# A change to a kernel

A Trainium2 kernel in raw Bass. Each change is traced through the code before it is run; then its result is given, and at the end why.

## The inputs

From the reference program:

~~~python
D_MODEL = 1024
BATCH = 1
SEQ = 512
DEPTH = 2
GRID_W = 64
CTX_LEN = 256
HEAD_DIM = 64
ATTN_DIM = D_MODEL // 2
N_Q_HEADS = ATTN_DIM // HEAD_DIM
N_KV_HEADS = N_Q_HEADS // 4
Q_PER_KV = N_Q_HEADS // N_KV_HEADS
KV_DIM = N_KV_HEADS * HEAD_DIM
GMLP_DIM = D_MODEL - ATTN_DIM
GMLP_GROUP_DIM = 128
N_GMLP_GROUPS = GMLP_DIM // GMLP_GROUP_DIM
CHUNK = 128
MIX_DIM = ATTN_DIM + GMLP_DIM
IN_DIM = ATTN_DIM + 2 * KV_DIM + 2 * GMLP_DIM
FF_DIM = 4 * D_MODEL
Q_BLOCK = 128
ROPE_THETA = 10000.0
EPS = 1e-6
N_MOD = 6
D_MIX = 1024
MLA_HEADS = 6
MLA_Q_RANK = 256
MLA_KV_RANK = 128
MLA_NOPE = 64
MLA_ROPE = 32
MLA_V = 64
POOL_WINDOWS = (2, 4, 8, 16)
POOL_GROUP = 64
POOL_WIDTH = POOL_GROUP * len(POOL_WINDOWS)
FOX_HEADS = 6
FOX_HEAD_DIM = 64
FOX_GATE_BIAS_INIT = 2.0
BLOCK_Q = 128
D_FF = 2816
IN_Q_A = MLA_Q_RANK
IN_KV_A = MLA_KV_RANK
IN_K_ROPE = MLA_ROPE
IN_POOL = POOL_WIDTH
IN_FOX_QKV = 3 * FOX_HEADS * FOX_HEAD_DIM
IN_FOX_F = FOX_HEADS
_drawn_inputs = setup_inputs
def setup_inputs(seed=0):
    out = dict(first_inputs(seed))
    for name, value in second_inputs(seed + 1).items():
        if name != "x":
            out[name + "_2"] = value
    return out
def setup_inputs(seed=0):
    import zlib
    import numpy as np
    out = dict(_drawn_inputs(seed))
    spreads = {}
    factors = {'ctx': 3.222,
     'norm1_g': 4.04,
     'q_norm_g': 8.0,
     'k_norm_g': 8.0,
     'gmlp_norm_g': 6.942,
     'b_spatial': 7.113,
     'norm2_g': 2.79,
     'ffn1_norm_2': 8.0,
     'mix_norm_2': 7.382,
     'q_a_norm_2': 8.0,
     'kv_a_norm_2': 21.626,
     'pool_scale_2': 8.0,
     'ffn2_norm_2': 8.0,
     'final_norm_2': 7.877}
    for name, (base, spread) in spreads.items():
        noise = np.random.default_rng([zlib.crc32(name.encode()), seed]).standard_normal(out[name].shape)
        drawn = base * np.exp(spread * noise) if base else spread * noise
        out[name] = __import__('jax').numpy.asarray(drawn.astype(out[name].dtype))
    for name, factor in factors.items():
        out[name] = (out[name] * factor).astype(out[name].dtype)
    return out
~~~

## The kernel

This version passes the check below. Parts that the changes do not touch are left out, as marked.

~~~python
import math
import numpy as np
import concourse.bass as bass
from concourse import mybir
F32 = mybir.dt.float32
F32R = mybir.dt.float32r
ALU = mybir.AluOpType
ACT = mybir.ActivationFunctionType
AX = mybir.AxisListType
P = 128
D = 1024
KD = D // P
T = 512
C = 256
# ... lines 15 to 17 left out
L = 2
# ... lines 19 to 25 left out
WMAX = FG * P
# ... lines 27 to 32 left out
K_IDENT, K_AVG_D, K_AVG256, K_AVG128, K_AVG64, K_ROT64, K_ROTM, K_MASK = [i * P for i in range(8)]
# ... lines 34 to 71 left out
        for half in range(2):
# ... lines 73 to 77 left out
R_N1, R_N2, R_GM, R_F1, R_MX, R_F2, R_FIN, R_QA, R_KVA, R_PS, R_C, R_QK, R_FB = (
    0, 16, 32, 40, 56, 72, 88, 96, 100, 102, 106, 122, 126)
def build_program(nc, a, out):
    from contextlib import ExitStack
    ctx = ExitStack()
    with ctx:
        slab = ctx.enter_context(nc.sbuf_tensor("slab", [P, 53120], F32))
        at = [nc.sbuf_base - 53120 * 4]
        def place(name, shape, dt=F32, offset=None):
            size = 4 * int(np.prod(shape[1:]))
            where = at[0] if offset is None else offset
            t = nc.alloc_sbuf_tensor_at(name, shape, dt, offset=where)
            if offset is None:
                at[0] += -(-size // 32) * 32
                assert at[0] <= base0 + 53120 * 4, name
            return t
        base0 = at[0]
        x_lat = place("x_lat", [P, KD, T])
        x_ctx = place("x_ctx", [P, KD, C])
        hh_lat = place("hh_lat", [P, KD, T], F32R)
        hl_lat = place("hl_lat", [P, KD, T], F32R)
        ctx0 = at[0]
        hh_ctx = place("hh_ctx", [P, KD, C], F32R)
        hl_ctx = place("hl_ctx", [P, KD, C], F32R)
        ctx_scr = place("ctx_scr", [P, 2 * KD * C], F32, ctx0)
        mid0 = at[0]
# ... lines 104 to 109 left out
        scr = place("scr", [P, 12288], F32, mid0)
# ... lines 111 to 120 left out
        w_hi_sb = place("w_hi_sb", [P, 2, WMAX], F32R)
        w_lo_sb = place("w_lo_sb", [P, 2, WMAX], F32R)
        konst = place("konst", [P, 8 * P])
        rope = place("rope", [P, 2, T])
        pool_k = place("pool_k", [P, 34])
        pc = place("pc", [P, P])
        bmod = place("bmod", [P, 96])
# ... lines 128 to 134 stand in the diff
        grs = place("grs", [P, 12, 1])
        gmu = place("gmu", [P, 12, 1])
        rq = place("rq", [P, 6, 8])
# ... lines 138 to 149 left out
        marks = place("marks", [P, 8])
        ps = ctx.enter_context(nc.psum_tensor("ps", [P, 8 * BANK], F32))
        ident = konst[:, K_IDENT:K_IDENT + P]
        def bank(b, n=BANK):
            return ps[:, b * BANK:b * BANK + n]
# ... lines 155 to 163 left out
        W = {"lat": T, "ctx": C}
# ... lines 165 to 176 left out
        S = {n: ctx.enter_context(nc.semaphore(n)) for n in names + dma_names}
        w_loaded = [S["w_loaded0"], S["w_loaded1"]]
        mod_loaded = [S[f"mod_loaded{i}"] for i in range(4)]
        fd_loaded = [S[f"fd_loaded{i}"] for i in range(3)]
        stages = []
# ... lines 182 to 185 left out
        class Stage:
            def __init__(self, kind, counts, chunks=0, **spec):
# ... lines 188 to 191 left out
                for n, k in counts.items():
                    totals[n] += k
                stages.append(self)
            def __getattr__(self, n):
                return self.spec[n]
# ... lines 197 to 203 stand in the diff
                               h_lo=KD * len(sets)), sets=sets, a_col=a_col, b_col=b_col, to_h=to_h, block2=block2, compact=compact)
        def col(r):
            return lambda s, m: pc[:, r + m:r + m + 1]
# ... lines 207 to 210 left out
        for l in range(L):
            both = ("lat", "ctx")
            more = both if l < L - 1 else ("lat",)
# ... lines 214 to 249 left out
        lat = ("lat",)
        for l in range(L):
            def half(s, m):
# ... lines 253 to 302 left out
        MB = 512
# ... lines 304 to 317 left out
        for st in stages:
# ... lines 319 to 342 left out
        def feed_acc(n, c):
            if n < 4:
                a0 = 10240 + 1024 * (n % 2) + MB * c
                return scr[:, a0:a0 + MB]
            a0 = 8192 + 1024 * (n % 2) + MB * c
            return z[:, a0:a0 + MB]
        def tile_ds(i):
# ... lines 350 to 358 stand in the diff
        Z1_TILES = (4, 5, 10, 11, 12, 13, 6, 7, 8, 9, 0, 1, 2, 3)
        ws_raw = scr[:, 7424:7936].rearrange("p (g q) -> p g q", g=4)
        ws_t = scr[:, 7936:8448].rearrange("p (g q) -> p g q", g=4)
        ws_bias = scr[:, 8448:8960].rearrange("p (g q) -> p g q", g=4)
        k_rs = {"lat": scr[:, 5888:6400], "ctx": scr[:, 6400:6656]}
# ... lines 364 to 408 left out
        norm_rs = {"lat": scr[:, 0:512], "ctx": scr[:, 512:768]}
        rs_diag = {"lat": scr[:, 0:512], "ctx": scr[:, 512:768]}
# ... lines 411 to 413 left out
        sq_sum = {"lat": z[:, 768:1280], "ctx": z[:, 1280:1536]}
# ... lines 415 to 425 left out
        def y_bank(t, half):
            return ((0, 1, 4, 5), (6, 7, 2, 3))[half][t]
        Y_SUMS = 384
        def late_square(st, s):
            return glu_up if st.block2 else sq_late[s]
        def running_sum(st, s):
            return sq_sum2 if st.block2 else sq_sum[s]
# ... lines 433 to 440 stand in the diff
                return C + T if st.s == "lat" else C
            return (qt + 1) * P
        def key_groups(st, qt):
# ... lines 444 to 569 left out
        with nc.Block() as block:
            @block.sync
            def _(sp):
                def load_chunk(st, c, slot, kt, src):
                    g = c + st.chunk0
                    sp.wait_ge(S["w_lo"], g - 1)
# ... lines 576 to 578 left out
                    sp.dma_start(dst, src).then_inc(w_loaded[slot], 16)
# ... lines 580 to 585 left out
                def load_pieces(st, c):
                    for n in feed_of.get((id(st), c), ()):
                        block, k0 = feed_pieces[n]
                        l, b = feed_blocks[block]
                        if n == 0:
                            sp.wait_ge(S["madd"], 1)
                        if n == 16:
                            ctx_att = [s for s in stages if s.kind == "attention"][0]
                            sp.wait_ge(S["q_los"], ctx_att.at("q_los", 8))
                        if n >= 3:
                            sp.wait_ge(S["fd_free"], n - 2)
                        sp.dma_start(feed_piece(n), a["w_mod"][l].rearrange("(k p) m -> p k m", p=P)[:, k0:k0 + 2, b * MB:(b + 1) * MB]
                                     ).then_inc(fd_loaded[n % 3], 16)
                def stream_fed(st, kt, src_of):
# ... lines 600 to 602 left out
                            load_pieces(st, c - 2)
                    load_pieces(st, st.chunks - 2)
                    load_pieces(st, st.chunks - 1)
                for st in stages:
# ... lines 607 to 614 stand in the diff
                        for t in range(CT):
# ... lines 616 to 627 stand in the diff
                                         ).then_inc(S["rope_loaded"], 16)
                        w = rows_of(a["w_in"][st.l], 0, KD)
                        for c in range(2 if st.l == 0 else 0, st.chunks):
                            load_chunk(st, c, c % 2, KD, w[:, :, Z1_TILES[c] * P:(Z1_TILES[c] + 1) * P])
                            if c == 3:
                                if st.chunk0:
                                    sp.wait_ge(S["chunk_done"], st.chunk0)
# ... lines 635 to 641 left out
                    elif st.kind == "linear_z2":
# ... lines 643 to 646 left out
                        for c in range(16):
                            if c == 4:
                                sp.wait_ge(S["chunk_done"], st.chunk0)
# ... lines 650 to 655 left out
                                for part in range(2):
                                    sp.dma_start(wkv_b[:, part, :, :], wkv[:, :, part, :]).then_inc(S["mla_loaded"], 16)
                            if c == 5:
                                sp.wait_ge(S["bd_zero"], st.mixer.at("bd_zero", 1))
# ... lines 660 to 663 left out
                            if c == 3:
                                load_chunk(st, c, 1, KD, w[:, :, 384:416])
                                raw = w_raw[:, 1, 0:KD * P].rearrange("p (k m) -> p k m", m=P)
                                for d0, s0, n in ((96, 400, 16), (112, 384, 16), (0, 1824, FOX_H)):
                                    sp.dma_start(raw[:, :, d0:d0 + n], w[:, :, s0:s0 + n]).then_inc(S["rf_loaded"], 16)
                            elif c == 15:
                                sp.wait_ge(S["w_lo"], st.chunk0 + c - 1)
                                sp.dma_start(w_raw[:, 1, 0:NULL_W], w[:, 0, 0:NULL_W]).then_inc(w_loaded[1], 16)
# ... lines 672 to 675 left out
                    elif st.kind == "linear_r":
                        w = a[st.src][st.l]
                        k0 = 0 if st.group is None else st.group * st.kt
# ... lines 679 to 695 left out
                    elif st.kind == "finish":
                        for t in range(TT):
                            sp.wait_ge(S["y_copied"], st.at("y_copied", t + 1))
# ... lines 699 to 703 left out
            def _(pe):
                def products(dst, wslot, kt, hi, lo, n, before=None, part=None):
                    for i in part or range(3 * kt):
# ... lines 707 to 709 left out
                        wh = w_hi_sb[:, wslot, k * P:(k + 1) * P]
                        wl = w_lo_sb[:, wslot, k * P:(k + 1) * P]
# ... lines 712 to 724 left out
                def product_pair(dsts, kt, hi, lo, n, before):
                    for k in range(kt):
                        before(k)
                        for s in range(2):
                            wh = w_hi_sb[:, s, k * P:(k + 1) * P]
                            wl = w_lo_sb[:, s, k * P:(k + 1) * P]
                            nc.tensor.matmul(dsts[s], wl, hi[:, k, 0:n], start=(k == 0), stop=False)
                            nc.tensor.matmul(dsts[s], wh, lo[:, k, 0:n], start=False, stop=False)
                            mm = nc.tensor.matmul(dsts[s], wh, hi[:, k, 0:n], start=False, stop=(k == kt - 1))
                            if k == kt - 1 and s == 0:
                                first = mm
                    return first, mm
# ... lines 737 to 782 left out
                def run_mixed(st, free):
                    with pe.Fori(1, st.chunks // 2) as i:
                        for s in range(2):
                            pe.wait_ge(S["w_lo"], i * 2 + (st.chunk0 + s + 1))
                            free(i * 2, s)
                            for k in range(KD):
                                dst = bank(2 + s)
                                wh = w_hi_sb[:, s, k * P:(k + 1) * P]
                                wl = w_lo_sb[:, s, k * P:(k + 1) * P]
# ... lines 792 to 828 left out
                def beside_units(st, u):
                    z2, mx = st.z2, st.mixer
                    c, part = chunk_of(u), u % PART
                    if c < len(Z2_TILES):
# ... lines 833 to 837 left out
                        if part == PART - 1:
                            mm.then_inc(S["chunk_done"], 1)
# ... lines 840 to 870 left out
                    if u == S_WIDE - 2:
                        pe.wait_ge(S["fox_vc"], mx.at("fox_vc", 3))
                        pe.wait_ge(S["w_lo"], z2.chunk0 + 16)
                        nc.tensor.matmul(bank(1)[0:NULL_W, 0:NULL_W], ident[:, 0:NULL_W], ident[:, 0:NULL_W],
                                         start=True, stop=True).then_inc(S["chunk_done"], 1)
# ... lines 876 to 887 left out
                for st in stages:
                    if st.kind == "setup":
# ... lines 890 to 893 left out
                        def turn_x(i0, i1):
                            for i in range(i0, i1):
                                if i >= 4:
                                    pe.wait_ge(S["x_copied"], i - 3)
                                for j in range(4):
                                    k = 4 * (i % 2) + j
                                    mm = nc.tensor.transpose(bank(i % 4)[:, j * P:(j + 1) * P],
                                                             z[:, (i // 2) * D + k * P:(i // 2) * D + (k + 1) * P], ident)
                                mm.then_inc(S["x_turned"], 1)
                        pe.wait_ge(S["x_loaded"], 16 * TT)
                        turn_x(0, 2 * TT)
                        pe.wait_ge(S["rows_loaded"], 16 * 18)
                        nc.tensor.transpose(bank(4, P), z[:, 6 * D:6 * D + P], ident)
# ... lines 907 to 923 stand in the diff
                            return mm
                        pe.wait_ge(S["silu_done"], 1)
# ... lines 926 to 946 stand in the diff
                                nc.tensor.matmul(bank(1), ident, konst[:, 0:512], start=True, stop=True)
                        if not st.compact:
                            norm_sum(st, up_banks)
                            continue
                        tiles = [(s, t) for s in st.sets for t in range(W[s] // P)]
                        if not feeds(linear[[x.chunk0 for x in linear].index(st.chunk0) - 1]):
                            idle_products(3)
                        pe.wait_ge(S["sumsq"], st.at("sumsq", 0))
                        for i, (s, t) in enumerate(tiles):
                            mm = nc.tensor.matmul(bank(0)[:, i:i + 1], sq_sum[s][:, t * P:(t + 1) * P],
# ... lines 957 to 959 left out
                        for i, (s, t) in enumerate(tiles):
                            pe.wait_ge(S["rs_diag"], st.at("rs_diag", i + 1))
                            mm = nc.tensor.matmul(rs_home(st, s)[:, t * P:(t + 1) * P], konst[:, K_AVG_D:K_AVG_D + P],
                                                  rs_diag[s][:, t * P:(t + 1) * P], start=True, stop=True)
                            if t == W[s] // P - 1:
                                mm.then_inc(S["rs_cast"], 1)
                        idle_products(2)
                    elif st.kind == "linear_z":
                        def free(c, s):
                            pe.wait_ge(S["z_taken"], c + (st.at("z_taken", 0) + s - 1))
                        def chunk(c, name):
                            hi, lo = h[name]
                            def before(k):
                                n = KD * (name == "ctx") + k + 1
                                pe.wait_ge(S["h_lo"], st.at("h_lo", n - 2 * KD))
# ... lines 975 to 989 left out
                        def q_squares(b, i0, i1):
                            for s in st.more:
                                for t in range(W[s] // P):
                                    for i in range(i0, i1):
                                        c0 = 8 * (t + TT * (s == "ctx")) + 2 * i
# ... lines 995 to 1006 stand in the diff
                            mm = chunk(c, name)
                            if name != (st.sets if c < 2 else st.more)[-1]:
                                continue
                            mm.then_inc(S["chunk_done"], 1)
# ... lines 1011 to 1032 left out
                            if c == 6:
                                if feeds(st):
                                    pe.wait_ge(S["madd"], 2)
# ... lines 1036 to 1042 left out
                            if c == 9:
                                pe.wait_ge(S["gm_t"], st.at("gm_t", 2))
                                g_turn(1)
                                if feeds(st):
                                    pe.wait_ge(S["madd"], 3)
                                    column_sums(2, 7)
                            if c in (11, 12, 13):
                                if c == 12:
                                    g_mix(1)
                                if c == 11 and feeds(st):
                                    pe.wait_ge(S["madd"], 4)
# ... lines 1054 to 1065 left out
                    elif st.kind == "linear_z2":
                        mx = st.mixer
                        def h_ready(k):
                            pe.wait_ge(S["h_lo"], st.at("h_lo", k + 1 - KD))
                        for c in range(Z2_AHEAD):
                            pe.wait_ge(S["w_lo"], st.chunk0 + c + 1)
                            pe.wait_ge(S["z_taken"], st.at("z_taken", c - 1))
                            products(bank(c % 2), c % 2, KD, hh_lat, hl_lat, T, h_ready if c == 0 else None
                                     ).then_inc(S["chunk_done"], 1)
# ... lines 1075 to 1111 left out
                    elif st.kind == "linear_glu":
                        def free(c, s):
                            n = "gate_taken" if s == 0 else "up_taken"
                            pe.wait_ge(S[n], c // 2 + st.at(n, 0))
                        first = st.group == 0
                        run_linear(st, free, up_banks, {"lat": st.x}, inputs="h_lo" if first else None, sums=first)
                    elif st.kind == "linear_r":
                        def taken(c, s):
                            pe.wait_ge(S["r_taken"], c + (st.at("r_taken", 0) + s - 1))
                        if st.group is None:
# ... lines 1122 to 1126 left out
                            for c in range(2):
                                pe.wait_ge(S["w_lo"], st.chunk0 + c + 1)
                                taken(0, c)
                                for k in order:
# ... lines 1131 to 1133 left out
                                    wh = w_hi_sb[:, c, k * P:(k + 1) * P]
                                    wl = w_lo_sb[:, c, k * P:(k + 1) * P]
# ... lines 1136 to 1277 left out
            def _(act):
                def split(g, slot, kt, width=None):
                    if kt is None:
                        return
                    width = width or kt * P
                    if not isinstance(g, int) or g >= 2:
                        act.wait_ge(S["chunk_done"], g - 1)
                    turn = turns(g, slot)
                    act.wait_ge(w_loaded[slot], turn)
                    nc.scalar.activation(w_hi_sb[:, slot, 0:width], w_raw[:, slot, 0:width], ACT.Copy
                                         ).then_inc(S["w_hi"], 1)
# ... lines 1289 to 1367 left out
                def take_out(st, pair):
                    act.wait_ge(S["pv_done"], st.at("pv_done", (pair + 1) * st.nq))
                    if not st.first and pair == 2:
                        act.wait_ge(S["chunk_done"], st.chunk0 - 1)
                    hi_copy(out_home(st, pair)[0], pair_bank(st, pair)).then_inc(S["ao_hi"], 1)
                for st in stages:
                    if st.kind == "setup":
# ... lines 1375 to 1398 left out
                        def take_x(i0, i1):
                            for i in range(i0, i1):
                                act.wait_ge(S["x_turned"], i + 1)
                                t, k0 = i // 2, 4 * (i % 2)
# ... lines 1403 to 1415 left out
                        nc.scalar.activation(pc[:], bank(4, P), ACT.Copy).then_inc(S["rows_copied"], 1)
                        nc.scalar.activation(bmod[:], bank(4)[:, P:P + 96], ACT.Copy).then_inc(S["rows_copied"], 1)
                        act.wait_ge(S["konst_loaded"], 32)
                        hi_copy(ident_r[:], ident).then_inc(S["r_const"], 1)
                        hi_copy(mask_r[:], konst[:, K_MASK:K_MASK + P]).then_inc(S["r_const"], 1)
# ... lines 1421 to 1431 left out
                    elif st.kind == "norm":
                        use_table(ACT.Sqrt)
                        act.wait_ge(S["sum_ready"], st.at("sum_ready", 1))
                        if st.compact:
                            n = sum(W[s] // P for s in st.sets)
                            root(rs_cols(st.sets), bank(0)[:, 0:n]).then_inc(S["root_ready"], 1)
                        for s in () if st.compact else st.sets:
                            root(rstd2 if st.block2 else norm_rs[s], bank({"lat": 0, "ctx": 4}[s], W[s])
                                 ).then_inc(S["root_ready"], 1)
# ... lines 1441 to 1447 stand in the diff
                                        ).then_inc(S["h_hi"], 1)
                    elif st.kind == "linear_z2":
                        deferred_root(st)
# ... lines 1451 to 1479 left out
                    elif st.kind == "linear_z":
# ... lines 1481 to 1491 left out
                        for c in range(st.chunks):
                            split(st.chunk0 + c + 2, c % 2, KD if c < 12 else next_kt(st))
                            if c == 3:
                                act.wait_ge(S["k_ms"], st.at("k_ms", 1))
                                root(k_rs["lat"], bank(2))
                                root(k_rs["ctx"], bank(3, C)).then_inc(S["k_root"], 1)
# ... lines 1498 to 1503 left out
                            act.wait_ge(S["chunk_done"], st.chunk0 + c + 1)
# ... lines 1505 to 1653 left out
            def _(dve):
                chain = [0]
                def link(ins):
                    chain[0] += 1
                    ins.then_inc(S["dve_chain"], 1)
                    dve.wait_ge(S["dve_chain"], chain[0])
                def split(g, slot, kt, width=None):
                    if kt is None:
                        return
                    width = width or kt * P
                    dve.wait_ge(S["w_hi"], g + 1)
                    nc.vector.tensor_tensor(w_lo_sb[:, slot, 0:width], w_raw[:, slot, 0:width],
                                            w_hi_sb[:, slot, 0:width].bitcast(F32), ALU.subtract).then_inc(S["w_lo"], 1)
# ... lines 1667 to 1670 left out
                def gain(l, i, conds):
                    r = (R_N1 if i == 0 else R_N2) + KD * l
                    for c in range(conds):
                        o = nc.vector.scalar_tensor_tensor(gains[:, l, i, c, :], modv[:, l, 24 * i + 8:24 * i + 16, c], 1.0,
                                                           pc[:, r:r + KD], ALU.add, ALU.mult)
                    return o
                acc_links = {}
                def add_pieces(st, c):
                    for n in feed_of.get((id(st), c), ()):
                        block, k0 = feed_pieces[n]
# ... lines 1681 to 1734 left out
                def rope_query(mx, hd):
# ... lines 1736 to 1745 left out
                    nc.vector.tensor_tensor(x, x, mla_tb[64:96, :], ALU.add).then_inc(S["mla_qf"], 1)
                def take_z2(z2, c):
                    dve.wait_ge(S["chunk_done"], z2.chunk0 + c + 1)
                    t = Z2_TILES[c]
                    if 5 <= t < 8:
                        nc.vector.scalar_tensor_tensor(zt(t), bank(c % 2 if c < Z2_AHEAD else 0), HD ** -0.5, rstd2, ALU.mult,
                                                       ALU.mult).then_inc(S["z_taken"], 1)
# ... lines 1753 to 1755 left out
                def ahead_of_unit(st, u):
                    c = chunk_ends(u)
                    if c is not None:
                        take_z2(st.z2, c)
                        if c == len(Z2_TILES) - 1:
                            nc.vector.memset(marks[:, 0:1], 0.0).then_inc(S["z_taken"], 1)
                def beside_units(st, u):
# ... lines 1763 to 1772 left out
                    if u in (14, 17):
# ... lines 1774 to 1776 left out
                        nc.vector.tensor_scalar(zt(3 + j), bank(1), pc[:, r:r + 1], None, ALU.mult).then_inc(S["pool_t"], 1)
                    if u == S_WIDE + 2:
                        for j in range(2):
                            dve.wait_ge(S["pool_hi"], mx.at("pool_hi", j + 1))
                            low(hl_lat[:, 3 + j, :], zt(3 + j), hh_lat[:, 3 + j, :]).then_inc(S["pool_lo"], 1)
# ... lines 1782 to 1790 left out
                for st in stages:
                    if st.kind == "setup":
# ... lines 1793 to 1795 left out
                        nc.vector.memset(marks[:, 0:1], 0.0).then_inc(S["t_ready"], 2)
                        nc.vector.memset(marks[:, 1:2], 0.0).then_inc(S["relu_ready"], 2)
                        nc.vector.memset(marks[:, 2:3], 0.0).then_inc(S["mid_lo"], 2)
                        dve.wait_ge(S["konst_loaded"], 32)
                        for i in range(2):
                            nc.vector.tensor_tensor(sel_b[64 * i:64 * i + 64, 0:FOX_H],
                                                    konst[64 * i:64 * i + 64, K_IDENT + 64 * i:K_IDENT + 64 * i + FOX_H],
                                                    konst[64 * i:64 * i + 64, K_IDENT + 64 * i + 32:K_IDENT + 64 * i + 32 + FOX_H],
                                                    ALU.add).then_inc(S["r_const"], 1)
                        nc.vector.tensor_reduce(row_sel[:], ident.rearrange("p (j q) -> p q j", j=4)[:, 0:2, :], AX.X, ALU.add
# ... lines 1806 to 1814 stand in the diff
                                dve.wait_ge(S["x_sq"], n0 + m + 1)
                                if m == 0:
                                    nc.vector.tensor_copy(sq_sum[s], x_square(n0)[:, 0:W[s]]).then_inc(S["x_sum"], 1)
                                    continue
                                dve.wait_ge(S["x_sum"], n0 + m)
                                o = nc.vector.tensor_tensor(sq_sum[s], sq_sum[s], x_square(n0 + m)[:, 0:W[s]], ALU.add)
                                o.then_inc(S["x_sum"], 1)
# ... lines 1822 to 1829 stand in the diff
                        add_biases()
                        def rstd(s):
                            n = st.sets.index(s) + 1
                            dve.wait_ge(S["root_ready"], st.at("root_ready", n))
                            rs = rstd2 if st.block2 else norm_rs[s]
                            nc.vector.reciprocal(rs, rs).then_inc(S["rstd_ready"], 1)
# ... lines 1836 to 1851 stand in the diff
                            dve.wait_ge(S["rs_col"], st.at("rs_col", 1))
# ... lines 1853 to 1859 stand in the diff
                            nc.vector.scalar_tensor_tensor(HL[s][:, m, :], norm_tmp[i % 2][:, 0:W[s]], st.b_col(s, m),
                                                           HH[s][:, m, :].bitcast(F32), ALU.add, ALU.subtract
                                                           ).then_inc(S["h_lo"], 1)
# ... lines 1863 to 1868 stand in the diff
                                if st.compact and m == 0:
# ... lines 1870 to 1876 stand in the diff
                    elif st.kind == "linear_z":
                        add_biases()
                        def g_stats(j, first, last):
                            tiles = g_tiles(j, st.more)
                            for n in range(first, last):
                                g, s, t = tiles[n]
# ... lines 1883 to 1911 left out
                        def turn(i, n, dst, st=st):
# ... lines 1913 to 1917 left out
                            nc.vector.tensor_tensor(dst, zt(i), rope_tmp, ALU.add).then_inc(S["q_fin"], 1)
# ... lines 1919 to 1922 left out
                        half = len(g_tiles(0, st.more)) // 2
# ... lines 1924 to 1932 left out
                                nc.vector.scalar_tensor_tensor(zt(4), zt(4), gk, k_rs["lat"], ALU.mult, ALU.mult
                                                               ).then_inc(S["k_n"], 1)
                                nc.vector.scalar_tensor_tensor(k_part("ctx"), zt(4, "ctx"), gk, k_rs["ctx"], ALU.mult, ALU.mult
                                                               ).then_inc(S["k_n"], 1)
# ... lines 1937 to 2053 left out
                                    low(tile_of(lo, c + s), prep_tmp[s], tile_of(hi, c + s)).then_inc(S["h_lo"], 1)
# ... lines 2055 to 2171 left out
            def _(pool):
                chain = [0]
                def link(ins):
                    chain[0] += 1
                    ins.then_inc(S["pool_chain"], 1)
                    pool.wait_ge(S["pool_chain"], chain[0])
# ... lines 2178 to 2259 left out
~~~

## The check

Each version is built for the chip and then run in the instruction-level simulator with its race detector on. The run must end, and the outputs must be finite and agree with the reference within bounds. A version can fail by a data race, a semaphore race, a deadlock, NaN or inf, wrong values, a read of memory that it has not written, or a refusal by the build. The simulator fills memory that was never written with NaN and refuses most reads of bytes that still belong to an earlier tile.

## Change 1, to the kernel above

~~~diff
--- before.py
+++ after.py
@@ -128,7 +128,7 @@
         modv = place("modv", [P, L, 48, 2])
         gains = place("gains", [P, L, 2, 2, KD])
         silu_c = place("silu_c", [P, 2, KD])
-        silu_w = place("silu_w", [P, KD, 32], F32, base0 + 4 * (2 * KD * T + KD * C))
+        silu_w = place("silu_w", [P, KD, 32], F32, mid0 + 4 * 1792)
         row_sel = place("row_sel", [P, 2])
         stats = place("stats", [P, 12, 6])
         mv = place("mv", [P, 12, 2])
@@ -197,7 +197,7 @@
             def at(self, name, k):
                 return self.base[name] + k
         def add_norm(sets, a_col, b_col, to_h=True, block2=False):
-            compact = to_h and any(s.chunks for s in stages)
+            compact = to_h
             n = 1 if compact else len(sets)
             counts = dict(rs_col=1, rs_diag=sum(W[s] // P for s in sets), rs_cast=len(sets)) if compact else dict(rstd_ready=n)
             Stage("norm", dict(counts, sum_ready=1, root_ready=n, norm_t=KD * len(sets), h_hi=KD * len(sets),
@@ -350,9 +350,16 @@
             return bass.ds(i, 1)
         def tile_of(t, i):
             return t[:, bass.ds(i, 1), :].rearrange("p a t -> p (a t)")
-        def mod_slot(n):
-            at0 = scr[:, 2048 + n * 4096:6144 + n * 4096] if n < 2 else (z[:, 6656:10752], ctx_scr[:, :])[n - 2]
+        MOD_ORDER = (0, 2, 1, 3)
+        def mod_slot(i):
+            at0 = (scr[:, 2048:6144], scr[:, 6144:10240], z[:, 6656:10752], scr[:, 2048:6144])[i]
             return at0.rearrange("p (k m) -> p k m", k=KD)
+        def mod_bank():
+            return bank(6)
+        def norm_items(st):
+            if st.chunk0:
+                return [(m, s) for s in st.sets for m in range(KD)]
+            return [(m, s) for half in (range(4), range(4, KD)) for s in st.sets for m in half]
         mod_rows = scr[:, 10240:12288]
         def mod_cols(l, b):
             return modv[:, l, 4 * b:4 * b + 4, :]
@@ -433,8 +440,8 @@
         def rs_cols(sets):
             return rs_col[:, 0:sum(W[s] // P for s in sets)]
         def rs_home(st, s):
-            if not st.compact:
-                return norm_rs[s]
+            if st.chunk0 == 0 and s == "ctx":
+                return bank(7, C)
             return bank({"lat": 2, "ctx": 6}[s], W[s])
         def n_keys(st, qt):
             if st.first:
@@ -607,8 +614,9 @@
                     if st.kind == "setup":
                         sp.dma_start(konst[:], a["consts"][:, 0:8 * P]).then_inc(S["konst_loaded"], 16)
                         w0 = a["w_mod"][0].rearrange("(k p) m -> p k m", p=P)
-                        def mod_load(n):
-                            sp.dma_start(mod_slot(n), w0[:, :, n * MB:(n + 1) * MB]).then_inc(mod_loaded[n], 16)
+                        def mod_load(i):
+                            n = MOD_ORDER[i]
+                            sp.dma_start(mod_slot(i), w0[:, :, n * MB:(n + 1) * MB]).then_inc(mod_loaded[i], 16)
                         for t in range(TT):
                             sp.dma_start(z[:, t * D:(t + 1) * D], a["x"][0, t * P:(t + 1) * P, :]).then_inc(S["x_loaded"], 16)
                         mod_load(0)
@@ -616,12 +624,13 @@
                             sp.dma_start(z[:, (TT + t) * D:(TT + t + 1) * D], a["ctx"][0, t * P:(t + 1) * P, :]
                                          ).then_inc(S["ctx_loaded"], 16)
                         mod_load(1)
-                        mod_load(2)
-                        mod_load(3)
                         for slot in range(2):
                             sp.dma_start(w_raw[:, slot, 0:KD * P].rearrange("p (k m) -> p k m", m=P),
                                          rows_of(a["w_in"][0], 0, KD)[:, :, Z1_TILES[slot] * P:(Z1_TILES[slot] + 1) * P]
                                          ).then_inc(w_loaded[slot], 16)
+                        mod_load(2)
+                        sp.wait_ge(S["mod_used"], 1)
+                        mod_load(3)
                     elif st.kind == "linear_z":
                         if st.l == 0:
                             sp.dma_start(rope[:], a["consts"][:, K_ROPE1:K_ROPE1 + 2 * T].rearrange("p (a t) -> p a t", a=2)
@@ -907,17 +916,18 @@
                         nc.tensor.transpose(bank(4)[:, P:P + 96], z[0:96, 6 * D + P:6 * D + 2 * P], konst[0:96, 0:96]
                                             ).then_inc(S["rows_turned"], 1)
                     elif st.kind == "mod":
-                        def block(n):
-                            pe.wait_ge(mod_loaded[n], 16)
-                            if n == 3:
-                                pe.wait_ge(S["mod_taken"], 1)
+                        def block(i):
+                            pe.wait_ge(mod_loaded[i], 16)
+                            if i:
+                                pe.wait_ge(S["mod_taken"], i)
                             for k in range(KD):
                                 r = 32 * (k % 4)
-                                mm = nc.tensor.matmul(bank(5 + n % 3)[r:r + 32, :], silu_w[:, k, :], mod_slot(n)[:, k, :],
+                                mm = nc.tensor.matmul(mod_bank()[r:r + 32, :], silu_w[:, k, :], mod_slot(i)[:, k, :],
                                                       start=(k < 4), stop=(k >= KD - 4))
                             mm.then_inc(S["mod_used"], 1)
-                        def columns(n):
-                            pe.wait_ge(S["mod_taken"], n + 1)
+                        def columns(i):
+                            pe.wait_ge(S["mod_taken"], i + 1)
+                            n = MOD_ORDER[i]
                             for m in range(4 * n, 4 * n + 4):
                                 mm = nc.tensor.matmul(bank(3)[:, 2 * m:2 * m + 2], mod_rows[:, m * P:(m + 1) * P], row_sel[:],
                                                       start=True, stop=True)
@@ -926,21 +936,55 @@
                         block(0)
                         pe.wait_ge(S["ctx_loaded"], 16 * CT)
                         turn_x(2 * TT, 2 * (TT + CT))
-                        block(1)
                         pe.wait_ge(S["x_copied"], 2 * (TT + CT))
                         pe.wait_ge(S["sel_rows"], 1)
                         columns(0)
-                        block(2)
-                        columns(1)
+                        block(1)
+                        nm = stages[2]
+                        tiles = [(s, t) for s in nm.sets for t in range(W[s] // P)]
                         pe.wait_ge(S["x_sum"], 2 * KD)
-                        for s, b in (("lat", 0), ("ctx", 4)):
-                            mm = nc.tensor.matmul(bank(b, W[s]), konst[:, K_AVG_D:K_AVG_D + P], sq_sum[s], start=True, stop=True)
+                        for i, (s, t) in enumerate(tiles):
+                            mm = nc.tensor.matmul(bank(0)[:, i:i + 1], sq_sum[s][:, t * P:(t + 1) * P],
+                                                  konst[:, K_AVG_D:K_AVG_D + 1], start=True, stop=True)
                         mm.then_inc(S["sum_ready"], 1)
+                        columns(1).then_inc(S["mod_turned"], 1)
+                        for i, (s, t) in enumerate(tiles):
+                            pe.wait_ge(S["rs_diag"], nm.at("rs_diag", i + 1))
+                            mm = nc.tensor.matmul(rs_home(nm, s)[:, t * P:(t + 1) * P], konst[:, K_AVG_D:K_AVG_D + P],
+                                                  rs_diag[s][:, t * P:(t + 1) * P], start=True, stop=True)
+                            if t == W[s] // P - 1:
+                                mm.then_inc(S["rs_cast"], 1)
+                        for i in range(2):
+                            nc.tensor.matmul(bank(1), ident, konst[:, 0:512], start=True, stop=True)
+                        zs = stages[3]
+                        def half_chunks(k0):
+                            for k in range(k0, k0 + 4):
+                                pe.wait_ge(S["h_lo"], nm.at("h_lo", 2 * k0 + k - k0 + 1))
+                                for c in range(2):
+                                    wh = w_hi_sb[:, c, k * P:(k + 1) * P]
+                                    wl = w_lo_sb[:, c, k * P:(k + 1) * P]
+                                    nc.tensor.matmul(bank(c), wl, hh_lat[:, k, :], start=(k == 0), stop=False)
+                                    nc.tensor.matmul(bank(c), wh, hl_lat[:, k, :], start=False, stop=False)
+                                    nc.tensor.matmul(bank(c), wh, hh_lat[:, k, :], start=False, stop=(k == KD - 1))
+                            for c in range(2):
+                                if k0 == 0:
+                                    block(2 + c)
+                                for k in range(k0, k0 + 4):
+                                    if c == 0:
+                                        pe.wait_ge(S["h_lo"], nm.at("h_lo", 2 * k0 + 4 + k - k0 + 1))
+                                    wh = w_hi_sb[:, c, k * P:(k + 1) * P]
+                                    wl = w_lo_sb[:, c, k * P:(k + 1) * P]
+                                    nc.tensor.matmul(bank(4 + c, C), wl, hh_ctx[:, k, :], start=(k == 0), stop=False)
+                                    nc.tensor.matmul(bank(4 + c, C), wh, hl_ctx[:, k, :], start=False, stop=False)
+                                    mm = nc.tensor.matmul(bank(4 + c, C), wh, hh_ctx[:, k, :], start=False, stop=(k == KD - 1))
+                                if k0:
+                                    mm.then_inc(S["chunk_done"], 1)
+                        for c in range(2):
+                            pe.wait_ge(S["w_lo"], zs.chunk0 + c + 1)
+                        half_chunks(0)
                         columns(2)
-                        block(3)
                         columns(3).then_inc(S["mod_turned"], 1)
-                    elif st.kind == "norm" and st.chunk0 == 0:
-                        pass
+                        half_chunks(4)
                     elif st.kind == "norm":
                         def idle_products(n):
                             for i in range(n):
@@ -995,12 +1039,14 @@
                                         mm = nc.tensor.matmul(bank(b)[:, c0:c0 + 2], squares(i, s)[:, t * P:(t + 1) * P],
                                                               konst[:, K_AVG64:K_AVG64 + P:HD], start=True, stop=True)
                             mm.then_inc(S["q_ms"], 1)
-                        for c in range(2):
-                            pe.wait_ge(S["w_lo"], st.chunk0 + c + 1)
-                            free(c, 0)
-                        product_pair([bank(c, T) for c in range(2)], KD, hh_lat, hl_lat, T,
-                                     lambda k: pe.wait_ge(S["h_lo"], st.at("h_lo", k + 1 - 2 * KD)))
-                        for c, name in [(0, "ctx"), (1, "ctx")] + [(c, s) for c in range(2, 14) for s in st.more]:
+                        begun = [(0, "ctx"), (1, "ctx")] if st.chunk0 else []
+                        if st.chunk0:
+                            for c in range(2):
+                                pe.wait_ge(S["w_lo"], st.chunk0 + c + 1)
+                                free(c, 0)
+                            product_pair([bank(c, T) for c in range(2)], KD, hh_lat, hl_lat, T,
+                                         lambda k: pe.wait_ge(S["h_lo"], st.at("h_lo", k + 1 - 2 * KD)))
+                        for c, name in begun + [(c, s) for c in range(2, 14) for s in st.more]:
                             if name == "lat":
                                 pe.wait_ge(S["w_lo"], st.chunk0 + c + 1)
                                 free(c, 0)
@@ -1441,7 +1487,7 @@
                         if st.chunk0 == 0:
                             for g in range(2):
                                 split(g, g, KD)
-                        for i, (m, s) in enumerate([(m, s) for s in st.sets for m in range(KD)]):
+                        for i, (m, s) in enumerate(norm_items(st)):
                             if st.to_h:
                                 act.wait_ge(S["norm_t"], st.at("norm_t", i + 1))
                                 hi_copy(HH[s][:, m, :], norm_tmp[i % 2][:, 0:W[s]], st.b_col(s, m)
@@ -1806,9 +1852,10 @@
                                                 ).then_inc(S["sel_rows"], 1)
                         dve.wait_ge(S["rows_copied"], 2)
                         link(nc.vector.tensor_scalar(pc[:, R_QK:R_QK + 2], pc[:, R_QK:R_QK + 2], HD ** -0.5, None, ALU.mult))
-                        def take_rows(n):
-                            dve.wait_ge(S["mod_used"], n + 1)
-                            nc.vector.tensor_copy(mod_rows[:, n * MB:(n + 1) * MB], bank(5 + n % 3)
+                        def take_rows(i):
+                            dve.wait_ge(S["mod_used"], i + 1)
+                            n = MOD_ORDER[i]
+                            nc.vector.tensor_copy(mod_rows[:, n * MB:(n + 1) * MB], mod_bank()
                                                   ).then_inc(S["mod_taken"], 1)
                         def sum_squares(s, n0):
                             for m in range(KD):
@@ -1822,8 +1869,7 @@
                         sum_squares("lat", 0)
                         take_rows(0)
                         sum_squares("ctx", KD)
-                        for n in range(1, 3):
-                            take_rows(n)
+                        take_rows(1)
                     elif st.kind == "mod":
                         pass
                     elif st.kind == "norm":
@@ -1836,16 +1882,18 @@
                             dve.wait_ge(S["rstd_ready"], st.at("rstd_ready", n))
                         if not st.compact:
                             rstd("lat")
-                        if st.chunk0 == 0:
-                            for g in range(2):
-                                split(g, g, KD)
-                            dve.wait_ge(S["mod_used"], 4)
-                            nc.vector.tensor_copy(mod_rows[:, 3 * MB:4 * MB], bank(5)).then_inc(S["mod_taken"], 1)
-                            dve.wait_ge(S["mod_turned"], 1)
-                            link(nc.vector.tensor_tensor(modv[:, 0, 0:16, :], bank(3, 32).rearrange("p (m c) -> p m c", c=2),
-                                                         bmod[:, 0:16].unsqueeze(2).to_broadcast([P, 16, 2]), ALU.add))
-                            gain(0, 0, 2).then_inc(S["madd"], 1)
-                            dve.wait_ge(S["madd"], 1)
+                        def half_modulation(half):
+                            dve.wait_ge(S["mod_turned"], half + 1)
+                            for m0 in (4 * half, 8 + 4 * half):
+                                o = nc.vector.tensor_tensor(modv[:, 0, m0:m0 + 4, :],
+                                                            bank(3)[:, 2 * m0:2 * m0 + 8].rearrange("p (m c) -> p m c", c=2),
+                                                            bmod[:, m0:m0 + 4].unsqueeze(2).to_broadcast([P, 4, 2]), ALU.add)
+                            link(o)
+                            for c in range(2):
+                                o = nc.vector.scalar_tensor_tensor(gains[:, 0, 0, c, 4 * half:4 * half + 4],
+                                                                   modv[:, 0, 8 + 4 * half:12 + 4 * half, c], 1.0,
+                                                                   pc[:, R_N1 + 4 * half:R_N1 + 4 * half + 4], ALU.add, ALU.mult)
+                            link(o)
                         if st.compact:
                             dve.wait_ge(S["root_ready"], st.at("root_ready", 1))
                             nc.vector.reciprocal(rs_cols(st.sets), rs_cols(st.sets)).then_inc(S["rs_col"], 1)
@@ -1853,7 +1901,9 @@
                             for i, (s, t) in enumerate([(s, t) for s in st.sets for t in range(W[s] // P)]):
                                 nc.vector.tensor_scalar(rs_diag[s][:, t * P:(t + 1) * P], ident, rs_col[:, i:i + 1], float(D),
                                                         ALU.mult, ALU.mult).then_inc(S["rs_diag"], 1)
-                        items = [(m, s) for s in st.sets for m in range(KD)]
+                        items = norm_items(st)
+                        if st.chunk0 == 0:
+                            half_modulation(0)
                         def lower(i):
                             m, s = items[i]
                             dve.wait_ge(S["h_hi"], st.at("h_hi", i + 1))
@@ -1863,6 +1913,17 @@
                         for i, (m, s) in enumerate(items):
                             if i == KD and not st.compact:
                                 rstd("ctx")
+                            if st.chunk0 == 0:
+                                if i == 1:
+                                    for g in range(2):
+                                        split(g, g, KD)
+                                if i == 6:
+                                    take_rows(2)
+                                if i == 8:
+                                    lower(i - 1)
+                                    take_rows(3)
+                                    half_modulation(1)
+                                    nc.vector.memset(marks[:, 2:3], 0.0).then_inc(S["madd"], 1)
                             if st.to_h:
                                 if i >= 2:
                                     dve.wait_ge(S["h_lo"], st.at("h_lo", i - 1))
@@ -1870,7 +1931,7 @@
                                     dve.wait_ge(S["rs_cast"], st.at("rs_cast", st.sets.index(s) + 1))
                                 nc.vector.scalar_tensor_tensor(norm_tmp[i % 2][:, 0:W[s]], X[s][:, m, :], st.a_col(s, m),
                                                                rs_home(st, s), ALU.mult, ALU.mult).then_inc(S["norm_t"], 1)
-                                if i >= 1:
+                                if i >= 1 and (i != 8 or st.chunk0):
                                     lower(i - 1)
                         if st.to_h:
                             lower(len(items) - 1)
~~~

### Trace

1. Hunks in order.
   - `silu_w` moves to `mid0 + 4 * 1792`, i.e. `scr[:, 1792:2048]`.
   - `compact = to_h`: the first norm becomes compact.
   - `MOD_ORDER`, four `mod_slot`s with slot 3 reusing slot 0, `mod_bank()` = bank 6, `norm_items`.
   - `rs_home`: ctx of the first norm goes to bank 7.
   - SP: mod loads reordered; load 3 waits `mod_used` 1.
   - PE "mod": blocks, columns, sum of squares, rs casts and chunks 0 and 1 of the first linear_z. The branch `elif st.kind == "norm" and st.chunk0 == 0: pass` goes.
   - PE linear_z: chunks 0 and 1 skipped when `chunk0` is 0.
   - ACT: item order. DVE: `take_rows(i)`, `half_modulation`, splits moved to i == 1, `take_rows` at 6 and 8, `madd` on a memset.

2. `silu_w` is 8·32 = 256 words, so 1792 to 2047, ending where `mod_slot(0)` starts at 2048. `norm_rs` and `rs_diag` use 0:768. The old place was word 10240 from `base0`, the start of `hl_lat`, which is now written before blocks 2 and 3 read it. The home of `norm_tmp` is left out, so its distance from 1792 cannot be confirmed.

3. Does `mod_load(3)` overwrite slot 0 too early? SP waits `mod_used` 1, which block(0)'s last matmul raises. PE matmuls complete in program order, as the Trainium skill's TensorE page states, so all eight reads are over. Slot 2, `z[:, 6656:10752]`, lies above the ctx rows (to 6144) and the parameter rows (to 6400). Both are clear.

4. Bank 6 hand-over: block(1) waits `mod_taken` 1, block(2) 2, block(3) 3. Each `take_rows(i)` waits `mod_used` i + 1. The ctx cast is in bank 7, so bank 6 serves only the blocks here.

5. Modulation columns. Order (0, 2, 1, 3) gives m 0..3 and 8..11 after `columns(1)`, which half 0 reads, and 4..7 and 12..15 for half 1. While DVE reads bank 3 for half 0, can `columns(2)` write it? That comes after `half_chunks(0)`, whose first wait is `h_lo` 1, raised by DVE only after `half_modulation(0)`. Ordered. The two `link(o)` calls cover the writes of `modv` and `gains` before their reads.

6. Is there a cycle? The items are lat 0..3, ctx 0..3, lat 4..7, ctx 4..7.
   - At i == 1 DVE splits on `w_hi`; ACT raises it before its items. PE then passes `w_lo` 2.
   - At i == 6, `lower(4)` has been issued, so `h_lo` reaches 5. PE needs 4 for the lat part and then runs block(2). `take_rows(2)` proceeds.
   - ctx k = 0..3 needs 5..8. `lower(7)` is issued at i == 8 before `take_rows(3)`, so block(3) is reached.
   - `half_chunks(4)` starts with `h_lo` 2·4 + 0 + 1 = 9, supplied by item 8. The last ctx wait is 16.
   No cycle appears.

7. First norm counts: `rs_col` 1, `rs_diag` 6, `rs_cast` 2, `sum_ready` 1, `root_ready` 1. The mod branch already raises `sum_ready` once and `rs_cast` twice, which is the whole allowance. What does PE do when the loop then reaches stages[2], this norm? Before, the removed `pass` branch caught it. Now the next test, `elif st.kind == "norm":`, catches it. Old line numbers 944 to 956 are nearly all printed, and no `chunk0` guard stands between that `elif` and the body. The loop head `for st in stages:` is followed at once by `if st.kind == "setup":`, so no skip is there.

8. Following that body with `st.chunk0 == 0` and `st.compact` true: `if not st.compact` does not leave. `[...].index(0) - 1` is -1, so `feeds` tests the last linear stage. If that is false, `idle_products(3)` writes `bank(1)` with `start=True`. Then `pe.wait_ge(S["sumsq"], st.at("sumsq", 0))` asks only for the stage's base count; in the first norm no earlier stage's work is on record in the print to make it block. Next, `nc.tensor.matmul(bank(0)[:, i:i + 1], ...)` runs for i = 0..5.

9. What do banks 0 and 1 hold at that time? `half_chunks(4)` has just finished lat chunks 0 and 1 in `bank(c)` and raised `chunk_done` to 1 and 2. ACT's linear_z waits only `chunk_done` ≥ chunk0 + c + 1 before its work on chunk c. PE waits for no `z_taken` before the repeated norm: the `free(c, s)` waits are in linear_z, after it. So the sums land in columns 0..5 of bank 0 while its consumer may be reading or has not yet read. The drain lines are left out, but that a consumer must read chunk 0 from bank 0 follows from the product being put there. The Trainium skill's PSUM page says a TensorE write and another engine's access to one bank and quadrant need a semaphore between them, even at disjoint columns. None stands here.

10. Continuing the same body: `rs_diag` waits up to 6 are already met, so PE writes banks 2 and 7 again, raises `rs_cast` by 2 more, and ends with `idle_products(2)`, which writes bank 1 unconditionally. Bank 1 holds unread lat chunk 1, so it is overwritten even if the `feeds` test suppressed the first three. The surplus `rs_cast` also lets the next norm's waits pass early, a later fault; whether `sum_ready` also gains one is in left-out lines.

11. linear_z on PE afterwards starts at c = 2 with `begun` empty, so nothing recomputes chunks 0 and 1. The damage stays.

12. Ranking. The new schedule itself has matching counts. The unguarded second pass through the norm branch on PE is certain by program text, and its first effect is a matmul into bank 1 or bank 0 unordered with the drains released by `chunk_done`. Wrong values and early semaphore passes come later. The race detector is expected to stop at the bank access. A hang is less likely, as the `sumsq` base would have to be unmet. The forecast is a data race on PSUM.

Verdict before the run: it fails with a data race (chance of passing: 6 in 100).

### Result

The version failed with a data race.

~~~text
PsumBankConflict: PSUM bank conflict (core 0): Activation READ(ps) and the earlier PE WRITE(ps) both use PSUM bank 0, partitions 0-31, and nothing orders them: the earlier instruction is PE instruction #236 and engine Activation is only synchronized with PE instructions through #220.
Prior Instruction I-1702 :  PE Matmult wait:S[sumsq]>=0 out=[dt.float32@ps_set:[[4096, 128], [1, 1]]] in=[dt.float32@konst_78_set+128:[[1024, 128], [1, 1]], dt.float32@z_63_set+768:[[10752, 128], [1, 128]]] start_tensor_calc=True stop_tensor_calc=True tile_size=(128, 128) tile_position=(0, 0) 
Current Instruction I-12386 : ACT Activation wait:S[chunk_done]>=1 out=[dt.float32@z_63_set+2048:[[10752, 128], [1, 512]]] in=[dt.float32@ps_set:[[4096, 128], [1, 512]], 0, 1, 0] func=ActivationFunctionType.Copy 
~~~

## Trying a fix

Steps 7 to 9 found this fault. I-1702, the `sumsq` >= 0 matmul from `z`+768 (`sq_sum["lat"]`), is PE #236 in the repeated norm body; I-12386, ACT's `chunk_done` >= 1 copy of bank 0, is ordered only through #220. A repair must keep PE out of that body for the first norm alone.

~~~diff
--- before.py
+++ after.py
@@ -986,4 +986,6 @@
                         columns(3).then_inc(S["mod_turned"], 1)
                         half_chunks(4)
+                    elif st.kind == "norm" and st.chunk0 == 0:
+                        pass
                     elif st.kind == "norm":
                         def idle_products(n):
~~~

The "mod" branch already does all the PE work of the first norm, with one `sum_ready` and two `rs_cast`. With the guard back, nothing writes banks 0 to 2 or 7 a second time, and chunk 2 waits for `z_taken` before reusing bank 0. Later norms have a nonzero `chunk0` and keep their body. The remaining risk is a second fault hidden so far, such as an overlap of `silu_w` with the left-out home of `norm_tmp`, or a count in a left-out line. Chance of passing: 86 in 100.

The patched version passed the check.

The run confirms the guard: with PE kept out of the norm body for `chunk0` 0, no race, deadlock or wrong value shows, though the patched version was not run on a chip. The patch cures the fault: it restores the two lines of the empty branch that the change deleted and keeps everything else of the change. The forecast's worry about the left-out home of `norm_tmp` was a guess; the pass shows no conflict there. No other printed place needs the same guard. That chunk 2 is the one to reuse bank 0 rests on left-out lines; the print shows only its `z_taken` wait.

## Why change 1 failed

The Trainium skill's PSUM page decides it: accesses by two engines to one bank and quadrant need a semaphore between them, whichever columns they touch. Before the change, the empty branch for the norm with `chunk0` 0 kept PE out of the body, and the first linear_z's products came later, behind `free`. By that page a collision on a chip gives a hardware error and wrong data, and even without overlap an early write replaces product columns.

The trace in hindsight. The forecast was right. Step 7 decided it by asking which branch catches `stages[2]` once `pass` is gone. Steps 8 and 9 then named the very pair, the row sums in bank 0 against the drain released by `chunk_done`.

Step 8 left two doubts. The message settles that the `sumsq` wait is for 0. The gap of 16 between the two PE numbers fits chunk 1's 12 ctx matmuls of the second half, three idle products and the sum, if the numbers count matmuls, so `idle_products(3)` likely ran. Step 9 inferred the drain, whose lines are left out, and the message shows it reading 512 columns.

The further faults in step 10, the unconditional idle writes to bank 1 and the surplus `rs_cast`, are not what the message reports. The patched version has neither. Step 2 left the place of `norm_tmp` open; no conflict there appears in the passing run.

To carry over. When a stage's work on one engine moves into an earlier stage's branch and its empty branch is deleted, follow the stage loop to the branch that now catches that stage. Check that this branch does not do the same work or raise the same semaphores a second time; here its matmuls went into PSUM banks that could still hold undrained products.
